# A change to a kernel

A Trainium2 kernel in raw Bass. Each change is traced through the code before it is run; then its result is given, and at the end why.

## The inputs

From the reference program:

~~~python
D_MODEL = 1024
BATCH = 1
SEQ = 256
DEPTH = 1
CHUNK = 64
EPS = 1e-6
D_MIX = D_MODEL
D_A = D_MIX // 2
A_HEADS = 4
A_HEAD_DIM = D_A // A_HEADS
GMLP_BLOCK = 128
D_B = D_MIX - D_A
B_HEADS = 4
B_KEY_DIM = D_B // B_HEADS
B_VAL_DIM = D_B // B_HEADS
D_BK = B_HEADS * B_KEY_DIM
D_BV = B_HEADS * B_VAL_DIM
D_IN = 2 * D_A + 2 * D_BK + 2 * D_BV
N_GROUPS = 4
EXPERTS_PER_GROUP = 8
N_EXPERTS = N_GROUPS * EXPERTS_PER_GROUP
TOP_K_IN_GROUP = 2
D_EXPERT = D_MODEL // 2
MOE_BLOCK = 256
GRID_W = 64
HEAD_DIM = 64
NA_HEADS = 8
NA_WIN_H = 8
NA_WIN_W = 16
GQA_HEADS = 8
GQA_KV_HEADS = 2
Q_BLOCK = 128
ROPE_THETA = 10000.0
PEER_HEADS = 8
PEER_NKEYS = 128
PEER_EXPERTS = PEER_NKEYS * PEER_NKEYS
PEER_QDIM = 256
PEER_HALF = PEER_QDIM // 2
PEER_TOPK = 16
PEER_CHUNK = 128
NA_WIDTH = NA_HEADS * HEAD_DIM
GQA_Q_WIDTH = GQA_HEADS * HEAD_DIM
GQA_KV_WIDTH = GQA_KV_HEADS * HEAD_DIM
IN_WIDTH = sum(IN_SPLITS)
IN_SPLIT_POINTS = tuple(int(p) for p in np.cumsum(IN_SPLITS)[:-1])
def setup_inputs(seed=0):
    out = dict(first_inputs(seed))
    for name, value in second_inputs(seed + 1).items():
        if name != "x":
            out[name + "_2"] = value
    return out
def setup_inputs(seed=0):
    import zlib
    import numpy as np
    out = dict(_drawn_inputs(seed))
    spreads = {}
    factors = {'hgrn_lower_bounds': 3.159,
     'b_group_router': 8.0,
     'b_expert_router': 2.845,
     'gqa_q_norm_g_2': 3.775,
     'gqa_k_norm_g_2': 3.196}
    for name, (base, spread) in spreads.items():
        noise = np.random.default_rng([zlib.crc32(name.encode()), seed]).standard_normal(out[name].shape)
        drawn = base * np.exp(spread * noise) if base else spread * noise
        out[name] = jnp.asarray(drawn.astype(out[name].dtype))
    for name, factor in factors.items():
        out[name] = (out[name] * factor).astype(out[name].dtype)
    return out
~~~

## The kernel

This version passes the check below. Parts that the changes do not touch are left out, as marked.

~~~python
from contextlib import ExitStack
import numpy as np
import concourse.bass as bass
from concourse import mybir
F32 = mybir.dt.float32
F32R = mybir.dt.float32r
U32 = mybir.dt.uint32
I32 = mybir.dt.int32
ALU = mybir.AluOpType
ACT = mybir.ActivationFunctionType
AX_X = mybir.AxisListType.X
P = 128
T = 256
NT = T // P
D = 1024
KD = D // P
EPS = 1e-6
BIG = -3.0e38
HEADS = 4
CHUNK = 64
N_CHUNKS = T // CHUNK
N_GROUPS = 4
N_EXPERTS = 32
PER_GROUP = N_EXPERTS // N_GROUPS
D_EXPERT = 512
SLOTS = 2 * T
BLOCK = 64
BLOCKS_MAX = T // BLOCK
SLOTS_PAD = SLOTS + T
NA_HEADS = 8
DH = 64
GRID_W = 64
KROWS = T // GRID_W
WIN_W = 16
RPB_H, RPB_W = 15, 31
RPB_ROWS = 2 * KROWS - 1
GQA_HEADS = 8
KV_HEADS = 2
N_QK = GQA_HEADS + KV_HEADS
SCALE = DH ** -0.5
PEER_HEADS = 8
NKEYS = 128
TOPK = 16
HP = 2 * PEER_HEADS
RING = 6
CHUNK_COLS = 4096
IN1_ORDER = (3, 2, 5, 4, 1, 0)
CH_OUT1 = 6
CH_MOE = CH_OUT1 + 2
# ... lines 50 to 52 left out
CH_PROJ = CH_IN2 + len(IN2_COLS)
CH_OUT2 = CH_PROJ + 2
CH_WQ = CH_OUT2 + 2
CH_END = CH_WQ + 4
LEAD_SLOT = 1
BLOCK2_SLOTS = (2, 3, 4, 5, 0)
IN1_SLOTS = 4
SPLIT = ([(n, 512) for n in range(6)] + [(CH_IN2 + i, IN2_COLS[i][1]) for i in range(len(IN2_COLS))]
         + [(CH_WQ + i, 512) for i in range(4)])
SPLIT_IN2 = 6
SPLIT_WQ = SPLIT_IN2 + len(IN2_COLS)
CJ = 2
RAW_SLOTS = 3
UNROLL = 6
ROUTING = 16
PEER_CHUNKS = NKEYS // CJ
HK = PEER_HEADS * TOPK
GT = 4
GROUPS = T // GT
HOTS = 4
PAIR = [(0, 0), (0, 1), (0, 2), (1, 0), (1, 1), (1, 2)]
PAIRS = N_EXPERTS // 2
CONST_PARTS = [("ident", P), ("iota", SLOTS), ("window", GRID_W), ("cos", NT * DH), ("sin", NT * DH),
               ("causal", P), ("scanmask", T), ("before", P), ("ones", P), ("group", N_EXPERTS)]
PARAM_PARTS = [("gain1", KD), ("vgain", HEADS), ("lb0", HEADS), ("lb1", HEADS), ("ogain", HEADS),
               ("gain2", KD), ("gain12", KD), ("gain22", KD)]
ROW_PARTS = [("qgain", DH), ("kgain", DH), ("b_s", HEADS * P), ("b_router", N_GROUPS + N_EXPERTS)]
def columns(parts):
    at, out = 0, {}
    for name, n in parts:
        out[name] = (at, at + n)
        at += n
    return out, at
CONST_AT, CONST_N = columns(CONST_PARTS)
PARAM_AT, PARAM_N = columns(PARAM_PARTS)
ROW_AT, ROW_N = columns(ROW_PARTS)
def constants():
    c = np.zeros((P, CONST_N), np.float32)
    def put(name, value):
        a, b = CONST_AT[name]
        c[:, a:b] = value
    p = np.arange(P)
    put("ident", np.eye(P))
    put("causal", (p[:, None] <= p[None, :]) & (p[:, None] // CHUNK == p[None, :] // CHUNK))
    put("scanmask", np.broadcast_to(np.arange(T) % CHUNK != 0, (P, T)))
    put("iota", np.broadcast_to(np.arange(SLOTS), (P, SLOTS)))
    put("before", p[:, None] < p[None, :])
    put("ones", 1.0)
    col = p % GRID_W
    start = np.clip(col - WIN_W // 2, 0, GRID_W - WIN_W)
    key = np.arange(GRID_W)
    inside = (key[None, :] >= start[:, None]) & (key[None, :] < start[:, None] + WIN_W)
    put("window", np.where(inside, 0.0, BIG))
    sec, nf = DH // 2, DH // 4
    t = np.arange(T)
    inv = np.float32(10000.0) ** (-np.arange(nf, dtype=np.float32) / np.float32(nf))
    ang_r = (t // GRID_W).astype(np.float32)[:, None] * inv[None, :]
    ang_c = (t % GRID_W).astype(np.float32)[:, None] * inv[None, :]
    cos = np.concatenate([np.cos(ang_r), np.cos(ang_r), np.cos(ang_c), np.cos(ang_c)], 1)
    sin = np.concatenate([-np.sin(ang_r), np.sin(ang_r), -np.sin(ang_c), np.sin(ang_c)], 1)
    put("cos", cos.reshape(NT, P, DH).transpose(1, 0, 2).reshape(P, NT * DH))
    put("sin", sin.reshape(NT, P, DH).transpose(1, 0, 2).reshape(P, NT * DH))
    put("group", np.broadcast_to(np.arange(N_EXPERTS) // PER_GROUP, (P, N_EXPERTS)))
    return c
def build(nc, dram, out):
    with ExitStack() as ctx:
        place = [16512]
        def keep(name, shape, dt=F32):
            n = 4
            for s in shape[1:]:
                n *= s
            t = nc.alloc_sbuf_tensor_at(name, shape, dt, offset=place[0])
            place[0] += (n + 31) // 32 * 32
            return t
        ARENA = 229344 - 176 * 1024
        ACTS = ARENA + RING * 16384
        def at(name, shape, offset, dt=F32):
            return nc.alloc_sbuf_tensor_at(name, shape, dt, offset=offset)
        def acts(name, shape, kib, dt=F32):
            return at(name, shape, ACTS + int(kib * 1024), dt)
        h = keep("h", [P, NT, D])
        NT_AT = place[0]
        nT = keep("nT", [P, KD, T])
        param = keep("param", [P, PARAM_N])
        rows_qk = keep("rows_qk", [P, ROW_AT["b_s"][0]])
        stat_ss = keep("stat_ss", [P, NT])
        stat_ms = keep("stat_ms", [P, NT])
        stat_sd = keep("stat_sd", [P, NT])
        stat_rs = keep("stat_rs", [P, NT])
        const = keep("const", [P, CONST_N])
        DEAD_AT = place[0] - 4 * (CONST_N - CONST_AT["causal"][0])
        rows = keep("rows", [P, ROW_N - ROW_AT["b_s"][0]])
        w_router = keep("w_router", [P, KD, N_GROUPS + N_EXPERTS])
        def c(name):
            a, b = CONST_AT[name]
            return const[:, a:b]
        def pr(name, i):
            a = PARAM_AT[name][0]
            return param[:, a + i:a + i + 1]
        def prs(name):
            a, b = PARAM_AT[name]
            return param[:, a:b]
        def row(name):
            a, b = ROW_AT[name]
            first = ROW_AT["b_s"][0]
            return rows_qk[:, a:b] if b <= first else rows[:, a - first:b - first]
        ident = c("ident")
        ring = [at(f"ring{s}", [P, CHUNK_COLS], ARENA + 16384 * s) for s in range(RING)]
        def ring8(s):
            return ring[s][:, :].rearrange("p (k f) -> p k f", k=8)
        ring_rest = [at(f"ring_rest{s}", [P, CHUNK_COLS], ARENA + 16384 * s, F32R) for s in range(RING)]
        def ring_rest8(s):
            return ring_rest[s][:, :].rearrange("p (k f) -> p k f", k=8)
        def ring4(s):
            return ring[s][:, :].rearrange("p (k f) -> p k f", k=4)
        half_lead1 = [at(f"half_lead1{b}", [P, CHUNK_COLS // 2], ARENA + 16384 * IN1_SLOTS + 8192 * b, F32R) for b in range(2)]
        half_lead2 = [at(f"half_lead2{b}", [P, CHUNK_COLS // 2], ARENA + 16384 * LEAD_SLOT + 8192 * b, F32R) for b in range(2)]
        nT_hi1 = at("nT_hi1", [P, KD, T], ARENA + 16384 * (IN1_SLOTS + 1), F32R)
        nT_hi = at("nT_hi", [P, KD, T], DEAD_AT, F32R)
        nT_lo = at("nT_lo", [P, KD, T], NT_AT, F32R)
        xhat = acts("xhat", [P, NT, D], 0)
        mixT = acts("mixT", [P, 8, T], 0)
        hF = acts("hF", [P, HEADS, T], 8)
        hK = acts("hK", [P, HEADS, T], 12)
        hB = acts("hB", [P, HEADS, T], 16)
        hD1 = acts("hD1", [P, HEADS, T], 20)
        hD2 = acts("hD2", [P, HEADS, T], 24)
        hEB = acts("hEB", [P, HEADS, T], 28)
        hQ = acts("hQ", [P, HEADS, T], 32)
        hQE = acts("hQE", [P, HEADS, T], 36)
        hQO = acts("hQO", [P, HEADS, T], 40)
        hI = acts("hI", [P, NT, 512], 44)
        hKL = acts("hKL", [P, NT, HEADS, P], 48)
        hSC = acts("hSC", [P, NT, HEADS, P], 52)
        hS = acts("hS", [P, N_CHUNKS - 1, HEADS, P], 56)
        hG = acts("hG", [P, HEADS, T], 62)
        mU = acts("mU", [P, HEADS, T], 66)
        mV = acts("mV", [P, NT, 512], 70)
        mSQ = acts("mSQ", [P, NT, 512], 74)
        hON = acts("hON", [P, NT, 512], 16)
        w_sT = acts("w_sT", [P, HEADS, P], 78)
        lbd = keep("lbd", [P, HEADS])
        lb = keep("lb", [P, HEADS])
        omlb = keep("omlb", [P, HEADS])
        vss = keep("vss", [P, NT * HEADS])
        vrs = keep("vrs", [P, NT * HEADS])
        oss = keep("oss", [P, NT * HEADS])
        ors = keep("ors", [P, NT * HEADS])
        pick_slot = acts("pick_slot", [P, NT, SLOTS], 8, F32R)
        xhat_lead = acts("xhat_lead", [P, NT, D], 52, F32R)
        xhat_rest = acts("xhat_rest", [P, NT, D], 60, F32R)
        pick_wt = acts("pick_wt", [P, NT, SLOTS], 12)
        pick_tmp = acts("pick_tmp", [P, NT, SLOTS], 16)
        xs = acts("xs", [P, KD, SLOTS_PAD], 20)
        x_blk = [acts(f"x_blk{j}", [P, KD, BLOCK], 4 + 2 * j) for j in range(2)]
        x_two = [acts(f"x_two{j}", [P, KD, 2 * BLOCK], (16, 0)[j], F32R) for j in range(2)]
        w_lead = [acts(f"w_lead{b}", [P, 4, 512], 52 + 8 * b, F32R) for b in range(2)]
        hid = [acts(f"hid{j}", [BLOCK, D_EXPERT], 44 + 2 * j) for j in range(2)]
        upv = [acts(f"upv{j}", [BLOCK, D_EXPERT], 68 + 2 * j) for j in range(2)]
        hT = [acts(f"hT{j}", [P, 4, BLOCK], 48 + j) for j in range(2)]
        y_blk = [acts(f"y_blk{j}", [BLOCK, D], 8 + 4 * j) for j in range(2)]
        slot_wt = acts("slot_wt", [P, SLOTS // P, T], 72)
        y_rows = acts("y_rows", [P, SLOTS // P, D], 20)
        gain_row = acts("gain_row", [P, D], 76)
        NE = N_GROUPS + N_EXPERTS
        lg = keep("lg", [P, NT, NE])
        g8 = keep("g8", [P, NT, 8])
        gm8 = keep("gm8", [P, NT, 8])
        gi8 = keep("gi8", [P, NT, 8], U32)
# ... lines 222 to 242 left out
        y_sorted = nc.dram_tensor("y_sorted", (SLOTS_PAD, D), F32, kind="Internal").ap()
        QK = N_QK * DH
# ... lines 245 to 263 left out
        rpb_wide = nc.dram_tensor("rpb_wide", (GRID_W, NA_HEADS, RPB_ROWS, GRID_W), F32, kind="Internal").ap()
# ... lines 265 to 287 left out
        WORK = ARENA + 40960
# ... lines 289 to 296 left out
        A = at("A", [P, NKEYS, T], ARENA + 3 * 16384)
# ... lines 298 to 302 left out
        bank = [ctx.enter_context(nc.psum_tensor(f"bank{i}", [P, 512], F32)) for i in range(8)]
        def sem(name):
            return ctx.enter_context(nc.semaphore(name))
        x_in = sem("x_in")
        const_in = sem("const_in")
        rows_in = sem("rows_in")
        ws_in = sem("ws_in")
        ring_full = [sem(f"ring_full{s}") for s in range(RING)]
        h_ready = sem("h_ready")
        stat_sum = sem("stat_sum")
        stat_mean = sem("stat_mean")
        stat_root = sem("stat_root")
        xhat_ready = sem("xhat_ready")
        xhat_turned = sem("xhat_turned")
# ... lines 317 to 415 left out
        paT_ready = sem("paT_ready")
        ya_done = sem("ya_done")
        ya_ready = sem("ya_ready")
        sb_done = sem("sb_done")
        tb_ready = sem("tb_ready")
        eb_ready = sem("eb_ready")
        pb_ready = sem("pb_ready")
        pb_turned = sem("pb_turned")
        pbT_ready = sem("pbT_ready")
        yb_done = sem("yb_done")
        yb_ready = sem("yb_ready")
        branch_done = sem("branch_done")
        merged_ready = sem("merged_ready")
        out2_done = sem("out2_done")
        keys_in = sem("keys_in")
        query_done = sem("query_done")
        query_act = sem("query_act")
        query_dve = sem("query_dve")
        score_done = sem("score_done")
        score_ready = sem("score_ready")
        routed = sem("routed")
        best_exp = sem("best_exp")
        gates_ready = sem("gates_ready")
        route_turned = sem("route_turned")
        route_ready = sem("route_ready")
        raw_full = [sem(f"raw_full{s}") for s in range(RAW_SLOTS)]
        chunk_used = sem("chunk_used")
        act_ready = sem("act_ready")
        lead_ready = sem("lead_ready")
        rest_ready = sem("rest_ready")
        hid_hi_ready = sem("hid_hi_ready")
        hid_lo_ready = sem("hid_lo_ready")
        hot_ready = sem("hot_ready")
        cur_ready = sem("cur_ready")
        hot_j_ready = sem("hot_j_ready")
        gates_done = sem("gates_done")
        gated = sem("gated")
        gain_f_in = sem("gain_f_in")
        out_ready = sem("out_ready")
        def chain(eng, s):
            n = [0]
            def link(ins):
                n[0] += 1
                ins.then_inc(s, 1)
                eng.wait_ge(s, n[0])
            return link
        def slot_of(n):
            if n < CH_MOE:
                return n % IN1_SLOTS
            return n % RING if n < CH_IN2 else BLOCK2_SLOTS[(n - CH_IN2) % len(BLOCK2_SLOTS)]
        def former(n):
            return max([i for i in range(n) if slot_of(i) == slot_of(n)], default=CH_OUT1 - 1)
        def landed(n):
            return 16 * sum(slot_of(i) == slot_of(n) for i in range(n + 1))
        def ring_wait(eng, n):
            eng.wait_ge(ring_full[slot_of(n)], landed(n))
        def chunk_read(n):
            if n < CH_OUT1:
                return proj_done, 2 * (n + 1)
            if n < CH_MOE:
                return out1_done, 2 * (n - CH_OUT1 + 1)
            if n < CH_IN2:
                pair, i = divmod(n - CH_MOE, RING)
                j, kind = PAIR[i]
                if kind == 2:
                    return down_done, 2 * (2 * pair + j + 1)
                return w_used, 2 * (2 * pair + j) + kind + 1
            if n < CH_PROJ:
                i = n - CH_IN2
                return (p2_done, (2, 3, 5, 7, 9)[i]) if i < 5 else (gate2_done, 2 * (i - 4))
            if n < CH_OUT2:
                return branch_done, 7 + n - CH_PROJ
            if n < CH_WQ:
                return out2_done, 2 * (n - CH_OUT2 + 1)
            return query_done, 2 * (n - CH_WQ + 1)
        def quad(t):
            return t[:, :].rearrange("p (m n) -> p m n", m=4)
        def spread(ap, shape):
            return ap.broadcast_to(shape)
        H_COUNT = [0, 4, 8, 10, 14, 18]
        def act_stats(act, n):
            if n == 0:
                act.wait_ge(x_in, 16)
            else:
                act.wait_ge(h_ready, H_COUNT[n])
            for t in range(NT):
                act.activation(xhat[:, t, :], h[:, t, :], ACT.Square,
                               accum_out=stat_ss[:, t:t + 1]).then_inc(stat_sum, 1)
            act.wait_ge(stat_mean, n + 1)
            act.activation(stat_sd[:, :], stat_ms[:, :], ACT.Sqrt).then_inc(stat_root, 1)
        def dve_stats(dve, link, n):
            dve.wait_ge(stat_sum, NT * (n + 1))
            dve.tensor_scalar(stat_ms[:, :], stat_ss[:, :], 1.0 / D, EPS, ALU.mult, ALU.add).then_inc(stat_mean, 1)
            dve.wait_ge(stat_root, n + 1)
            link(dve.reciprocal(stat_rs[:, :], stat_sd[:, :]))
        def dve_xhat(dve):
            for t in range(NT):
                dve.tensor_scalar(xhat[:, t, :], h[:, t, :], stat_rs[:, t:t + 1], None,
                                  ALU.mult).then_inc(xhat_ready, 1)
        def pe_turn(pe, m):
            pe.wait_ge(xhat_ready, NT * (m + 1))
            for b in range(4):
                for k in (2 * b, 2 * b + 1):
                    for t in range(NT):
                        last = pe.transpose(bank[b][:, (k % 2) * T + t * P:(k % 2) * T + (t + 1) * P],
                                            xhat[:, t, k * P:(k + 1) * P], ident)
                last.then_inc(xhat_turned, 1)
        def act_nT(act, m, gain):
            for b in (0, 2):
                act.wait_ge(xhat_turned, 4 * m + b + 1)
                for k in (2 * b, 2 * b + 1):
                    last = act.activation(nT[:, k, :], bank[b][:, (k % 2) * T:(k % 2 + 1) * T], ACT.Copy,
                                          scale=pr(gain, k))
                last.then_inc(nT_act, 1)
        def dve_nT(dve, m, gain):
            for b in (1, 3):
                dve.wait_ge(xhat_turned, 4 * m + b + 1)
                for k in (2 * b, 2 * b + 1):
                    last = dve.tensor_scalar(nT[:, k, :], bank[b][:, (k % 2) * T:(k % 2 + 1) * T], pr(gain, k),
                                             None, ALU.mult)
                last.then_inc(nT_dve, 1)
        def wait_nT(eng, m):
            eng.wait_ge(nT_act, 4 + 2 * m)
            eng.wait_ge(nT_dve, 4 + 2 * m)
        SPLIT_TURN = {0: 0, 2: 6, 3: 10}
        def act_nT_lead(act, m, gain, nT_hi):
            for b in range(4):
                act.wait_ge(xhat_turned, 4 * m + b + 1)
                for k in (2 * b, 2 * b + 1):
                    last = act.activation(nT_hi[:, k, :], bank[b][:, (k % 2) * T:(k % 2 + 1) * T], ACT.Copy,
                                          scale=pr(gain, k))
                last.then_inc(nT_act, 1)
        def dve_nT_rest(dve, m, gain, nT_hi):
            for b in range(4):
                dve.wait_ge(nT_act, SPLIT_TURN[m] + b + 1)
                for k in (2 * b, 2 * b + 1):
                    last = dve.scalar_tensor_tensor(nT_lo[:, k, :], bank[b][:, (k % 2) * T:(k % 2 + 1) * T], pr(gain, k),
                                                    nT_hi[:, k, :].bitcast(F32), ALU.mult, ALU.subtract)
                last.then_inc(nT_dve, 1)
        def wait_nT_split(pe, m):
            pe.wait_ge(nT_act, SPLIT_TURN[m] + 4)
            pe.wait_ge(nT_dve, SPLIT_TURN[m] + 4)
        def half_view(tile, i, half):
            width = SPLIT[i][1]
            first = 0 if half is None else 4 * half * width
            return tile[:, first:first + 4 * width].rearrange("p (k f) -> p k f", k=4)
        def half_lead(i, half):
            return half_view((half_lead1 if i < SPLIT_IN2 else half_lead2)[half], i, None)
        def act_half(act, i, half):
            n, chunk = 2 * i + half, SPLIT[i][0]
            ring_wait(act, chunk)
            if n >= 2:
                act.wait_ge(half_hi_used, n - 1)
                act.wait_ge(half_rest, n - 1)
            act.activation(half_lead(i, half), half_view(ring[slot_of(chunk)], i, half), ACT.Copy).then_inc(half_hi, 1)
        def pool_half(pool, i, half):
            slot = slot_of(SPLIT[i][0])
            pool.wait_ge(half_hi, 2 * i + half + 1)
            pool.tensor_tensor(half_view(ring_rest[slot], i, half), half_view(ring[slot], i, half),
                               half_lead(i, half).bitcast(F32), ALU.subtract).then_inc(half_rest, 1)
        def pe_half(pe, i, half, outs, done):
            rest_in = half_view(ring_rest[slot_of(SPLIT[i][0])], i, half)
            lead_in = half_lead(i, half)
            x_hi = nT_hi1 if i < SPLIT_IN2 else nT_hi
            def product(dst, by_channel, tile, w, x, k, start, stop):
                part = slice(tile * P, (tile + 1) * P)
                if by_channel:
                    return pe.matmul(dst, w[:, k, part], x[:, 4 * half + k, :], start=start, stop=stop)
                return pe.matmul(dst, x[:, 4 * half + k, part], w[:, k, :], start=start, stop=stop)
            pe.wait_ge(half_hi, 2 * i + half + 1)
            begins = True
            for dst, by_channel, tile, ends in outs:
# ... lines 588 to 599 left out
        def pe_columns(pe, dst, s, m):
            for k in range(KD):
                last = pe.matmul(dst, ring8(s)[:, k, m * P:(m + 1) * P], nT[:, k, :],
                                 start=(k == 0), stop=(k == KD - 1))
            return last
        def pe_rows(pe, dst, s, t, width=512):
            w = ring[s][:, 0:KD * width].rearrange("p (k f) -> p k f", k=KD)
            for k in range(KD):
                last = pe.matmul(dst, nT[:, k, t * P:(t + 1) * P], w[:, k, :],
                                 start=(k == 0), stop=(k == KD - 1))
            return last
        def pair_fill(pair, i):
            return 16 * pair + landed(CH_MOE + i)
        W_SLOT = [(CH_MOE + i) % RING for i in range(RING)]
        GATHER_BANK = [0, 1, 2, 3, 6, 7, 0, 1]
        IN1_BANK = [4, 5, 6, 7, 0, 1, 2, 3, 4, 5, 6, 7]
        OUT1_BANK = [5, 6, 7, 0]
        QUERY_BANK = [4, 5, 6, 7, 0, 1, 2, 3]
        def fill(i, at_n):
            return 16 * (at_n // RAW_SLOTS + 1) + 16 * (UNROLL // RAW_SLOTS) * i
        BRANCH_BANK = [(0, 1, 2, 3), (5, 6, 7, 4)]
        block = ctx.enter_context(nc.Block())
        @block.sync
        def _(sp):
            def load(n, src, cols=CHUNK_COLS, k=8):
                if n >= IN1_SLOTS:
                    sp.wait_ge(*chunk_read(former(n)))
                dst = ring[slot_of(n)][:, 0:cols].rearrange("p (k f) -> p k f", k=k)
                sp.dma_start(dst, src).then_inc(ring_full[slot_of(n)], 16)
            sp.dma_start(h[:, :, :], dram["x"].rearrange("(t p) d -> p t d", p=P)).then_inc(x_in, 16)
            sp.dma_start(const[:, :], dram["const"]).then_inc(const_in, 16)
            sp.dma_start(param[:, :], dram["param"]).then_inc(const_in, 16)
# ... lines 632 to 649 left out
            for i in range(RPB_ROWS):
                first = (RPB_H // 2 - (KROWS - 1) + i) * RPB_W + RPB_W // 2
                src = bass.AP(rpb.tensor, first, [[RPB_H * RPB_W, NA_HEADS], [-1, GRID_W], [1, GRID_W]])
                sp.dma_start(rpb_wide[:, :, i, :].rearrange("c a d -> a c d"), src).then_inc(rpb_spread, 16)
            sp.wait_ge(h_ready, 4)
            sp.dma_start(gain_row[:, :], dram["final_gain"].broadcast_to([P, D])).then_inc(gain_in, 16)
            def expert_source(i, pair):
                j, kind = PAIR[i]
                e = 2 * pair + j
                if kind == 2:
                    return dram["w_down"][bass.ds(e, 1)].rearrange("e (k p) f -> p (e k) f", p=P), 4
                w = dram["w_gate"] if kind == 0 else dram["w_up"]
                return w[bass.ds(e, 1)].rearrange("e (k p) f -> p (e k) f", p=P), 8
            for i in range(RING):
                src, k = expert_source(i, 0)
                load(CH_MOE + i, src, k=k)
            with sp.Fori(1, PAIRS) as pair:
                for i, (j, kind) in enumerate(PAIR):
                    s = (CH_MOE + i) % RING
                    if kind == 2:
                        sp.wait_ge(down_done, 4 * pair + 2 * j - 2)
                    else:
                        sp.wait_ge(w_used, 4 * pair + 2 * j + kind - 3)
                    src, k = expert_source(i, pair)
# ... lines 674 to 692 left out
            for i in range(4):
                load(CH_WQ + i, dram["w_q"][:, i * 512:i * 512 + 512].rearrange("(k p) f -> p k f", p=P))
            sp.wait_ge(h_ready, H_COUNT[4])
            sp.dma_start(keysT[:, :, :], dram["keysT"].rearrange("c (a n) -> c a n", n=NKEYS)).then_inc(keys_in, 16)
            def stream(slot, table, chunk):
                sp.dma_start(raw[slot][:, :], dram[table][bass.ds(chunk, 1)].rearrange("e p f -> p (e f)")).then_inc(raw_full[slot], 16)
# ... lines 699 to 701 left out
            def stream_next(n, slot, table):
                sp.wait_ge(chunk_used, n - RAW_SLOTS + 1)
                stream(slot, table, n if table == "u" else n - PEER_CHUNKS)
            turns = PEER_CHUNKS // RAW_SLOTS
            with sp.Fori(1, turns) as i:
                for slot in range(RAW_SLOTS):
                    stream_next(i * RAW_SLOTS + slot, slot, "u")
            for n in range(turns * RAW_SLOTS, (turns + 1) * RAW_SLOTS):
                stream_next(n, n % RAW_SLOTS, "u" if n < PEER_CHUNKS else "v")
            with sp.Fori(turns + 1, 2 * PEER_CHUNKS // RAW_SLOTS) as i:
                for slot in range(RAW_SLOTS):
# ... lines 713 to 721 left out
        def _(pool):
# ... lines 723 to 729 left out
            for i in range(SPLIT_IN2):
                for half in range(2):
                    pool_half(pool, i, half)
            pool.wait_ge(h_ready, 4)
            pool.memset(xs[:, :, SLOTS:], 0.0).then_inc(xs_zero, 1)
            pool.wait_ge(xhat_lead_ready, 1)
            pool.tensor_tensor(xhat_rest[:, :, :], xhat[:, :, :], xhat_lead[:, :, :].bitcast(F32),
                               ALU.subtract).then_inc(xhat_rest_ready, 1)
            pool.wait_ge(xs_act, KD // 2)
# ... lines 739 to 743 left out
                def many_copies(e, peeled):
                    first = pool.value_load(starts_i[0:1, bass.ds(e, 1)], min_val=0, max_val=SLOTS)
                    for b in range(BLOCKS_MAX):
                        if b or not peeled:
                            pool.wait_ge(many_up, e * BLOCKS_MAX + b)
                        pool.tensor_copy(x_blk[0][:, :, :], xs[:, :, bass.ds(first + b * BLOCK, BLOCK)]).then_inc(x_ready, 1)
# ... lines 750 to 753 left out
                def expert_input(e, j, peeled):
                    first = pool.value_load(starts_i[0:1, bass.ds(e, 1)], min_val=0, max_val=SLOTS)
                    pool.tensor_copy(x_blk[j][:, :, :], xs[:, :, bass.ds(first, BLOCK)]).then_inc(x_ready, 1)
                    if not peeled:
                        pool.wait_ge(w_used, 2 * e - 2)
                    pool.wait_ge(x_hi_ready, e + 1)
                    pool.tensor_tensor(x_two[j][:, :, BLOCK:], x_blk[j][:, :, :], x_two[j][:, :, 0:BLOCK].bitcast(F32),
                                       ALU.subtract).then_inc(x_lo_ready, 1)
# ... lines 762 to 772 left out
            def pool_rest(n, at_n):
                slot, b = at_n % RAW_SLOTS, at_n % 2
                pool.wait_ge(lead_ready, n + 1)
                pool.tensor_tensor(rest[slot][:, :], raw[slot][:, :], lead[b][:, :].bitcast(F32),
                                   ALU.subtract).then_inc(rest_ready, 1)
# ... lines 778 to 784 left out
            def weigh_hot(g, b):
                pool.tensor_copy(cur_g[:, b, :], bestT[:, bass.ds(g * GT, GT)]).then_inc(cur_ready, 1)
                pool.wait_ge(cur_ready, g + 1)
                pool.wait_ge(hot_ready, g + 1)
                pool.tensor_tensor(hot[b][:, 1, :, :], hot[b][:, 1, :, :],
                                   spread(cur_g[:, b, :].unsqueeze(2), [P, GT, NKEYS]), ALU.mult).then_inc(hot_j_ready, 1)
# ... lines 791 to 794 left out
        def _(act):
# ... lines 796 to 836 left out
            act.wait_ge(v_ms, 1)
            act.activation(vrs[:, :], vss[:, :], ACT.Sqrt).then_inc(v_sd, 1)
            act.wait_ge(vh_ready, 1)
            for t in range(NT):
                act.wait_ge(o_done, t + 1)
                act.activation(mSQ[:, t, :], bank[t][:, :], ACT.Square).then_inc(o_sq, 1)
            act.wait_ge(o_ms, 1)
            act.activation(ors[:, :], oss[:, :], ACT.Sqrt).then_inc(o_sd, 1)
            act_stats(act, 1)
            act_nT(act, 1, "gain2")
            act.activation(xhat_lead[:, :, :], xhat[:, :, :], ACT.Copy).then_inc(xhat_lead_ready, 1)
            act.wait_ge(gneg_ready, 1)
            for t in range(NT):
                act.activation(gex[:, t, :], lg[:, t, 0:N_GROUPS], ACT.Exp, bias=gneg[:, t:t + 1],
                               accum_out=gsum[:, t:t + 1]).then_inc(gsum_ready, 1)
            act.wait_ge(eneg_ready, 1)
            for t in range(NT):
# ... lines 854 to 888 left out
                def split_lead(e, pair, j, kind, peeled):
                    slot = W_SLOT[3 * j + kind]
                    act.wait_ge(ring_full[slot], pair_fill(pair, 3 * j + kind))
                    for half in range(2):
                        n = 4 * e + 2 * kind + half
                        if kind or not peeled:
                            act.wait_ge(w_lead_used, n - 1)
                            act.wait_ge(w_rest_ready, n - 1)
                        act.activation(w_lead[half][:, :, :], ring8(slot)[:, 4 * half:4 * half + 4, :],
                                       ACT.Copy).then_inc(w_lead_ready, 1)
                def low(e, j, kind):
                    act.wait_ge(w_used, 2 * e + kind + 1)
                    act.activation((hid, upv)[kind][j][:, :], bank[2 * kind + j][BLOCK:P, :],
                                   ACT.Copy).then_inc((gate_low, up_low)[kind], 1)
                def silu(e, j):
                    act.wait_ge(gate_sum, e + 1)
                    act.activation(hid[j][:, :], hid[j][:, :], ACT.Silu).then_inc(sil_ready, 1)
                def turned(e, j):
                    act.wait_ge(hid_turned, e + 1)
                    act.activation(hT[j][:, :, :].rearrange("p f s -> p (f s)"), bank[4 + j][:, 0:4 * BLOCK],
                                   ACT.Copy).then_inc(hT_ready, 1)
                def copy_store(e, pair, j, peeled):
                    act.wait_ge(down_done, 2 * e + 1)
                    if not peeled:
                        act.wait_ge(y_stored, 16 * e - 16)
                    act.activation(y_blk[j][:, 0:512], bank[6][0:BLOCK, :], ACT.Copy).then_inc(y_act, 1)
                    first = act.value_load(starts_i[0:1, bass.ds(e, 1)], min_val=0, max_val=SLOTS)
                    act.wait_ge(y_act, e + 1)
                    act.wait_ge(y_dve, e + 1)
                    if j or not peeled:
                        act.wait_ge(y_stored, 16 * e)
                    act.dma_start(y_sorted[bass.ds(first, BLOCK)], y_blk[j][:, :]).then_inc(y_stored, 16)
                def expert_scalar(e, pair, j, peeled, former_peeled):
                    act.wait_ge(x_ready, e + 1)
                    act.activation(x_two[j][:, :, 0:BLOCK], x_blk[j][:, :, :], ACT.Copy).then_inc(x_hi_ready, 1)
                    split_lead(e, pair, j, 0, peeled and j == 0)
                    if not peeled:
                        copy_store(e - 2, pair - 1, j, former_peeled)
                    split_lead(e, pair, j, 1, False)
                    if j or not peeled:
                        turned(e - 1, 1 - j)
                    low(e, j, 0)
                    silu(e, j)
                    low(e, j, 1)
# ... lines 933 to 954 left out
            for t in range(NT):
                act.wait_ge(p2_done, t + 1)
                act.activation(qk_sq[:, t, 0:512], bank[4 + t][:, :], ACT.Square)
                act.activation(qk[:, t, 0:512], bank[4 + t][:, :], ACT.Copy).then_inc(p2_act, 1)
            act.wait_ge(p2_done, 3)
            kv = bank[6][:, :].rearrange("p (t f) -> p t f", t=NT)
            act.activation(qk_sq[:, :, 512:], kv[:, :, 0:KV_HEADS * DH], ACT.Square)
            act.activation(qk[:, :, 512:], kv[:, :, 0:KV_HEADS * DH], ACT.Copy)
            act.activation(vb[:, :, :], kv[:, :, KV_HEADS * DH:], ACT.Copy).then_inc(p2_act, 1)
            for half in range(2):
                act_half(act, SPLIT_IN2 + 3, half)
            act.wait_ge(qk_ms, 1)
            act.activation(qk_rs[:, :], qk_ss[:, :], ACT.Sqrt).then_inc(qk_sd, 1)
            for half in range(2):
                act_half(act, SPLIT_IN2 + 4, half)
# ... lines 970 to 979 left out
            for i in range(NA_HEADS):
                act.wait_ge(ta_ready, i + 1)
                for t in range(NT):
                    act.activation(prob_a[:, t, :], prob_a[:, t, :], ACT.Exp, bias=top_a[:, t:t + 1],
                                   accum_out=sum_a[:, t:t + 1]).then_inc(ea_ready, 1)
                act.wait_ge(tb_ready, i + 1)
                if i:
                    act.wait_ge(pb_turned, i)
                for t in range(NT):
                    act.activation(prob_b[:, t, :], bank[1][:, t * T:(t + 1) * T], ACT.Exp, bias=top_b[:, t:t + 1],
                                   scale=SCALE, accum_out=sum_b[:, t:t + 1]).then_inc(eb_ready, 1)
                if i % 2:
                    dst = sga if i < 4 else sgb
                    for b in range(2):
                        use = i - 1 + b
# ... lines 995 to 1025 left out
            def act_column(n, at_n):
                act.wait_ge(chunk_used, n + 1)
                dst = A[:, bass.ds(n * CJ, CJ), :].rearrange("p j t -> p (j t)")
                act.activation(dst, bank[4 + at_n % 2][:, :], ACT.Gelu).then_inc(act_ready, 1)
            def act_lead(n, at_n, loaded):
                slot, b = at_n % RAW_SLOTS, at_n % 2
                act.wait_ge(raw_full[slot], loaded)
                act.activation(lead[b][:, :], raw[slot][:, :], ACT.Copy).then_inc(lead_ready, 1)
# ... lines 1034 to 1050 left out
        def _(pe):
# ... lines 1052 to 1054 left out
            def whole(i, outs, done):
                for half in range(2):
                    pe_half(pe, i, half, outs, done)
            for n, part in enumerate(IN1_ORDER):
# ... lines 1059 to 1063 left out
                if part in (4, 1):
                    outs = [(bank[banks[t]][:, :], False, t, True) for t in range(NT)]
                else:
                    outs = [(bank[banks[m // 2]][:, (m % 2) * T:(m % 2 + 1) * T], True, m, m % 2 == 1) for m in range(4)]
                whole(n, outs, proj_done)
# ... lines 1069 to 1091 left out
            for pair in range(2):
                if pair:
                    pe.wait_ge(state_ready, 1)
                dst = bank[7 if pair == 0 else 4]
                for g in (2 * pair, 2 * pair + 1):
                    for t in range(NT):
# ... lines 1098 to 1101 left out
            for t in range(NT):
                pe.wait_ge(sc_masked, t + 1)
                pe.wait_ge(qk_ready, 5)
                pe.wait_ge(state_ready, 1 if t == 0 else 3)
                for hd in range(HEADS):
                    dst = bank[t][:, hd * P:(hd + 1) * P]
# ... lines 1108 to 1164 left out
            def expert_in(dst, w, block_in):
                for k in range(KD):
                    last = pe.matmul(dst[0:BLOCK, :], block_in[:, k, :], ring8(w)[:, k, :],
                                     start=(k == 0), stop=(k == KD - 1))
                return last
            def expert_turn(dst, hidden):
                for f in range(4):
                    last = pe.matmul(dst[:, f * BLOCK:(f + 1) * BLOCK], hidden[:, f * P:(f + 1) * P],
                                     ident[0:BLOCK, 0:BLOCK], start=True, stop=True)
                return last
            def expert_out(half, w, hidden_t):
                for f in range(4):
                    last = pe.matmul(bank[6 + half][0:BLOCK, :], hidden_t[:, f, :],
                                     ring4(w)[:, f, half * 512:(half + 1) * 512], start=(f == 0), stop=(f == 3))
                return last
# ... lines 1180 to 1205 left out
            with pe.Else():
                def product(e, j, kind, peeled):
# ... lines 1208 to 1211 left out
                    for ready, used in ((w_lead_ready, w_lead_used), (w_rest_ready, w_used)):
                        for half in range(2):
                            pe.wait_ge(ready, 4 * e + 2 * kind + half + 1)
                            rows = slice(4 * half, 4 * half + 4)
                            part = w_lead[half] if ready is w_lead_ready else ring_rest8(W_SLOT[3 * j + kind])[:, rows, :]
                            for k in range(4):
                                last = pe.matmul(bank[2 * kind + j][:, :], x_two[j][:, 4 * half + k, :], part[:, k, :],
# ... lines 1219 to 1222 left out
                def turn(e, j, peeled):
                    pe.wait_ge(hid_ready, e + 1)
                    if not peeled:
                        pe.wait_ge(hT_ready, e - 1)
                    expert_turn(bank[4 + j], hid[j]).then_inc(hid_turned, 1)
                def down(e, pair, j, first):
                    pe.wait_ge(ring_full[W_SLOT[3 * j + 2]], pair_fill(pair, 3 * j + 2))
                    pe.wait_ge(hT_ready, e + 1)
                    for half in range(2):
                        if not first:
                            pe.wait_ge((y_act, y_dve)[half], e)
                        expert_out(half, W_SLOT[3 * j + 2], hT[j]).then_inc(down_done, 1)
# ... lines 1235 to 1290 left out
            def scores(dst, qT, kT, key_pair, i):
                part = slice((i % 2) * DH, (i % 2) * DH + DH)
                for t in range(NT):
                    last = pe.matmul(dst[:, t * T:(t + 1) * T], qT[part, i // 2, t * P:(t + 1) * P], kT[part, key_pair, :],
                                     start=True, stop=True)
                return last
            def turn_probs(dst, prob):
                for k in range(NT):
                    for t in range(NT):
                        last = pe.transpose(dst[:, k * T + t * P:k * T + (t + 1) * P], prob[:, t, k * P:(k + 1) * P], ident)
                return last
            def weigh(dst, v, first, prob_t):
                for k in range(NT):
                    last = pe.matmul(dst, v[:, k, first:first + DH], prob_t[:, k, :], start=(k == 0), stop=(k == NT - 1))
                return last
            def both_scores(i):
                scores(bank[0], qaT, kaT, i // 2, i).then_inc(sa_done, 1)
                scores(bank[1], qbT, kbT, i // 4, i).then_inc(sb_done, 1)
# ... lines 1309 to 1368 left out
            def bank_free(n, peeled):
                if not peeled or n >= 2:
                    pe.wait_ge(act_ready, n - 1)
            def columns_of(tile, table):
                if table == "u":
                    return tile[:, :].rearrange("p (k j i) -> p k j i", k=KD, j=CJ)
                return tile[:, :].rearrange("p (j d) -> p j d", j=CJ)
# ... lines 1376 to 1406 left out
            def gate_products(g, b, peeled):
                pe.wait_ge(hot_j_ready, g + 1)
                if not peeled:
                    pe.wait_ge(gated, g - HOTS + 1)
                for t in range(GT):
                    last = pe.matmul(bank[4 + b][:, t * NKEYS:(t + 1) * NKEYS], hot[b][:, 0, t, :], hot[b][:, 1, t, :],
                                     start=True, stop=True)
                last.then_inc(gates_done, 1)
# ... lines 1415 to 1447 left out
        def _(dve):
# ... lines 1449 to 1471 left out
            def chunks(tile):
                return tile[:, :, :].rearrange("p a (n s) -> p (a n) s", s=CHUNK)
# ... lines 1474 to 1489 left out
                def pick(tile):
                    return tile[:, :, :].rearrange("p a (n e s) -> p (a n) e s", e=2, s=CHUNK)[:, :, odd, :]
# ... lines 1492 to 1516 left out
            for g in range(HEADS):
                dve.wait_ge(mixed_done, g // 2 + 1)
                src = bank[7 if g < 2 else 4][:, (g % 2) * T:(g % 2 + 1) * T].rearrange("p (t i) -> p t i", t=NT)
                bias = spread(row("b_s")[:, g * P:(g + 1) * P].unsqueeze(1), [P, NT, P])
                dst = mixT[:, g, :].rearrange("p (t i) -> p t i", t=NT)
# ... lines 1522 to 1536 left out
            for half in range(2):
                for t in range(NT):
                    dve.wait_ge(out1_done, 2 * half + t + 1)
                    dst = h[:, t, half * 512:(half + 1) * 512]
                    dve.tensor_tensor(dst, bank[OUT1_BANK[2 * half + t]][:, :], dst, ALU.add).then_inc(h_ready, 1)
            dve_stats(dve, link, 1)
            dve_xhat(dve)
# ... lines 1544 to 1611 left out
                def many_vector(e, peeled):
                    for b in range(BLOCKS_MAX):
                        n = e * BLOCKS_MAX + b
                        dve.wait_ge(many_up, n + 1)
                        dve.wait_ge(sil_ready, n + 1)
                        dve.tensor_tensor(hid[0][:, :], bank[2][0:BLOCK, :], hid[0][:, :], ALU.mult).then_inc(hid_ready, 1)
                        dve.wait_ge(many_down, 2 * n + 2)
                        if b or not peeled:
                            dve.wait_ge(many_stored, 16 * n)
                        dve.tensor_copy(y_blk[0][:, 512:], bank[7][0:BLOCK, :]).then_inc(y_dve, 1)
# ... lines 1622 to 1625 left out
                def split_rest(e, j, kind):
                    slot = W_SLOT[3 * j + kind]
                    for half in range(2):
                        part = slice(4 * half, 4 * half + 4)
                        dve.wait_ge(w_lead_ready, 4 * e + 2 * kind + half + 1)
                        dve.tensor_tensor(ring_rest8(slot)[:, part, :], ring8(slot)[:, part, :],
                                          w_lead[half][:, :, :].bitcast(F32), ALU.subtract).then_inc(w_rest_ready, 1)
                def total(e, j, kind):
                    dve.wait_ge((gate_low, up_low)[kind], e + 1)
                    dst = (hid, upv)[kind][j]
                    return dve.tensor_tensor(dst[:, :], bank[2 * kind + j][0:BLOCK, :], dst[:, :],
                                             ALU.add).then_inc((gate_sum, up_sum)[kind], 1)
                def copy(e, j, peeled):
                    dve.wait_ge(down_done, 2 * e + 2)
                    if not peeled:
                        dve.wait_ge(y_stored, 16 * e - 16)
                    dve.tensor_copy(y_blk[j][:, 512:], bank[7][0:BLOCK, :]).then_inc(y_dve, 1)
                def expert_vector(e, j, peeled, former_peeled):
                    split_rest(e, j, 0)
                    if not peeled:
                        copy(e - 2, j, former_peeled)
                    split_rest(e, j, 1)
                    total(e, j, 0)
                    total(e, j, 1)
                    dve.wait_ge(up_sum, e + 1)
                    dve.wait_ge(sil_ready, e + 1)
                    dve.tensor_tensor(hid[j][:, :], hid[j][:, :], upv[j][:, :], ALU.mult).then_inc(hid_ready, 1)
# ... lines 1653 to 1661 left out
            for use in range(4):
                half, t = divmod(use, NT)
                dve.wait_ge(moe_done, use + 1)
                dst = h[:, t, half * 512:(half + 1) * 512]
                dve.tensor_tensor(dst, bank[use][:, :], dst, ALU.add).then_inc(h_ready, 1)
            dve_stats(dve, link, 2)
            dve.wait_ge(gain_in, 16)
            for t in range(NT):
                dve.scalar_tensor_tensor(h[:, t, :], h[:, t, :], stat_rs[:, t:t + 1], gain_row[:, :],
                                         ALU.mult, ALU.mult).then_inc(h_ready, 1)
            dve_stats(dve, link, 3)
            dve_xhat(dve)
            dve_nT_rest(dve, 2, "gain12", nT_hi)
            def halves(ap, half):
                return ap.rearrange("p (s e f) -> p s e f", s=2, e=2)[:, :, half, :]
            dve.wait_ge(h_ready, H_COUNT[3])
            for i, gain in enumerate(("qgain", "kgain")):
                for t in range(NT):
# ... lines 1680 to 1756 left out
            for half in range(2):
                for t in range(NT):
                    dve.wait_ge(out2_done, 2 * half + t + 1)
                    dst = h[:, t, half * 512:(half + 1) * 512]
                    dve.tensor_tensor(dst, bank[2 * half + t][:, :], dst, ALU.add).then_inc(h_ready, 1)
            dve_stats(dve, link, 4)
            dve_xhat(dve)
# ... lines 1764 to 1768 left out
            def best_of(views):
                for lo in (0, 8):
                    for score, value, _ in views:
                        last = dve.max(value[:, lo:lo + 8], score)
                    link(last)
                    for score, value, place in views:
                        last = dve.max_index(place[:, lo:lo + 8], value[:, lo:lo + 8], score)
                    link(last)
                    if lo == 0:
                        for score, value, _ in views:
                            last = dve.match_replace(score, value[:, 0:8], score, BIG)
                        link(last)
# ... lines 1781 to 1786 left out
            def half_of(tile, t, half):
                return tile[:, t, :, :].rearrange("p (a e) k -> p a e k", e=2)[:, :, half, :]
# ... lines 1789 to 1813 left out
            def lead_of(dst, src):
                return dve.tensor_copy(dst, src)
            def split_chunk(n, at_n, loaded):
                slot, b = at_n % RAW_SLOTS, at_n % 2
                dve.wait_ge(raw_full[slot], loaded)
                dve.wait_ge(chunk_used, n - 1)
                lead_of(lead[b][:, :], raw[slot][:, :]).then_inc(lead_ready, 1)
                dve.wait_ge(lead_ready, n + 1)
                dve.tensor_tensor(rest[slot][:, :], raw[slot][:, :], lead[b][:, :].bitcast(F32), ALU.subtract).then_inc(rest_ready, 1)
# ... lines 1823 to 1826 left out
            def one_hots(g, b):
                whole = [P, 2, GT, NKEYS]
                dve.tensor_tensor(hot[b][:, :, :, :], spread(c("iota")[:, 0:NKEYS].unsqueeze(1).unsqueeze(1), whole),
                                  spread(ijT[:, :, bass.ds(g * GT, GT)].unsqueeze(3), whole),
                                  ALU.is_equal).then_inc(hot_ready, 1)
            def gate_columns(g, b):
                dve.wait_ge(gates_done, g + 1)
                view = A[:, :, bass.ds(g * GT, GT)]
                dve.tensor_tensor(view, bank[4 + b][:, :].rearrange("p (t j) -> p j t", t=GT), view, ALU.mult).then_inc(gated, 1)
# ... lines 1836 to 1851 left out
            def split_hidden(n, at_n):
                c, b = n - PEER_CHUNKS, at_n % 2
                src = A[:, bass.ds(c * CJ, CJ), :]
                lead_of(hid_hi[b][:, :, :], src).then_inc(hid_hi_ready, 1)
                dve.wait_ge(hid_hi_ready, c + 1)
                dve.tensor_tensor(hid_lo[b][:, :, :], src, hid_hi[b][:, :, :].bitcast(F32), ALU.subtract).then_inc(hid_lo_ready, 1)
            def split_both(n, at_n, loaded):
                split_chunk(n, at_n, loaded)
                split_hidden(n, at_n)
# ... lines 1861 to 1873 left out
            for use in range(4):
                half, t = divmod(use, NT)
                dve.wait_ge(chunk_used, 2 * PEER_CHUNKS)
                dst = h[:, t, half * 512:(half + 1) * 512]
                dve.tensor_tensor(dst, bank[2 * half + t][:, :], dst, ALU.add).then_inc(h_ready, 1)
            dve_stats(dve, link, 5)
            dve.wait_ge(gain_f_in, 16)
# ... lines 1881 to 1886 left out
    def across(a):
        return a.reshape(-1, P).T
# ... lines 1889 to 1918 left out
def kernel(**inputs):
    import concourse.bacc as bacc
    from concourse.bass_utils import run_bass_kernel_spmd
    arrays = layouts(inputs)
    nc = bacc.Bacc("TRN2", target_bir_lowering=False, num_devices=1)
    dram = {k: nc.dram_tensor(f"in_{k}", v.shape, mybir.dt.from_np(v.dtype), kind="ExternalInput").ap()
            for k, v in arrays.items()}
    out = nc.dram_tensor("out", (T, D), F32, kind="ExternalOutput").ap()
    build(nc, dram, out)
    r = run_bass_kernel_spmd(nc, [{f"in_{k}": v for k, v in arrays.items()}], core_ids=[0])
    return r.results[0]["out"].reshape(1, T, D)
~~~

## The check

Each version is built for the chip and then run in the instruction-level simulator with its race detector on. The run must end, and the outputs must be finite and agree with the reference within bounds. A version can fail by a data race, a semaphore race, a deadlock, NaN or inf, wrong values, a read of memory that it has not written, or a refusal by the build. The simulator fills memory that was never written with NaN and refuses most reads of bytes that still belong to an earlier tile.

## Change 1, to the kernel above

~~~diff
--- before.py
+++ after.py
@@ -138,6 +138,7 @@
         stat_ss = keep("stat_ss", [P, NT])
         stat_ms = keep("stat_ms", [P, NT])
         stat_sd = keep("stat_sd", [P, NT])
+        stat_warm = keep("stat_warm", [P, NT])
         stat_rs = keep("stat_rs", [P, NT])
         const = keep("const", [P, CONST_N])
         DEAD_AT = place[0] - 4 * (CONST_N - CONST_AT["causal"][0])
@@ -493,17 +494,26 @@
         def spread(ap, shape):
             return ap.broadcast_to(shape)
         H_COUNT = [0, 4, 8, 10, 14, 18]
+        H_COUNT_0 = [0, 4, 7, 9, 14, 17]
+        OTHER_TABLES = (2, 4, 5)
         def act_stats(act, n):
+            if n in OTHER_TABLES:
+                act.wait_ge(stat_root, n)
+                act.activation(stat_warm[:, :], stat_sd[:, :], ACT.Sqrt)
             if n == 0:
                 act.wait_ge(x_in, 16)
             else:
-                act.wait_ge(h_ready, H_COUNT[n])
-            for t in range(NT):
-                act.activation(xhat[:, t, :], h[:, t, :], ACT.Square,
-                               accum_out=stat_ss[:, t:t + 1]).then_inc(stat_sum, 1)
+                act.wait_ge(h_ready, H_COUNT_0[n])
+            act.activation(xhat[:, 0, :], h[:, 0, :], ACT.Square, accum_out=stat_ss[:, 0:1]).then_inc(stat_sum, 1)
             act.wait_ge(stat_mean, n + 1)
             act.activation(stat_sd[:, :], stat_ms[:, :], ACT.Sqrt).then_inc(stat_root, 1)
         def dve_stats(dve, link, n):
+            if n == 0:
+                dve.wait_ge(x_in, 16)
+            else:
+                dve.wait_ge(h_ready, H_COUNT[n])
+            dve.scalar_tensor_tensor(xhat[:, 1, :], h[:, 1, :], 1.0, h[:, 1, :], ALU.mult, ALU.mult,
+                                     accum_out=stat_ss[:, 1:2]).then_inc(stat_sum, 1)
             dve.wait_ge(stat_sum, NT * (n + 1))
             dve.tensor_scalar(stat_ms[:, :], stat_ss[:, :], 1.0 / D, EPS, ALU.mult, ALU.add).then_inc(stat_mean, 1)
             dve.wait_ge(stat_root, n + 1)
~~~

### Trace

**Step 1. The diff in order.**
- Hunk 1 adds `stat_warm`, [P, 2] fp32, between `stat_sd` and `stat_rs`. It takes 32 bytes and shifts every later `keep` tile.
- Hunk 2a adds `H_COUNT_0 = [0, 4, 7, 9, 14, 17]` and `OTHER_TABLES = (2, 4, 5)`.
- Hunk 2b, `act_stats`: for n in 2, 4, 5 a wait on `stat_root` and a dummy Sqrt into `stat_warm`. The h wait becomes `H_COUNT_0[n]`. ACT squares only tile 0, into `xhat[:, 0, :]` and `stat_ss[:, 0:1]`.
- Hunk 2c, `dve_stats`: a wait on `x_in` or `H_COUNT[n]`, then a DVE square of tile 1 into `xhat[:, 1, :]` and `stat_ss[:, 1:2]`, incrementing `stat_sum`.

**Step 2. Does the shift break an aliased address?**
`NT_AT` is taken before `nT`, so it does not move. `DEAD_AT` is computed after `const` from `place[0]`, so it moves 32 bytes with `const`. CONST_N is 128+512+64+128+128+128+256+128+128+32 = 1632 columns, or 6528 bytes, a multiple of 32, so `DEAD_AT` still lands on "causal". `nT_hi` covers 8192 bytes from there over the same tiles as before, because those tiles moved by the same 32 bytes.

**Step 3. Space below ARENA.**
ARENA is 229344 − 180224 = 49120. From 16512: h 8192, nT 8192, param 192, rows_qk 512, five stats 160, const 6528, rows 2208, w_router 1152, seven small tiles 224, lg 288, and g8, gm8, gi8 192 reach 44352. More `keep` calls may sit in the omitted lines 222 to 242, so the total cannot be formed. The growth is 32 bytes against 4768 bytes left after the printed tiles.

**Step 4. Do the `H_COUNT_0` values cover h tile 0?**
The adds run with `half, t = divmod(use, NT)`, so tile 0 is complete at the third of four.
- n=1: increments 1 to 4. Tile 0 is complete at 3 and the wait is 4.
- n=2: increments 5 to 8. Tile 0 is complete at 7 and the wait is 7.
- n=3: the in-place gain gives 9 for t=0 and 10 for t=1. The wait is 9.
- n=4: increments 11 to 14. Tile 0 is complete at 13 and the wait is 14.
- n=5: increments 15 to 18. Tile 0 is complete at 17 and the wait is 17.

All these increments are attached to DVE instructions. The Trainium skill's PSUM page gives that queue as strict FIFO with updates on completion. At counts 7, 9 and 17 the DVE still writes only `h[:, 1, ...]`, which is disjoint from ACT's read. The later in-place rewrite of `h[:, 0, :]` follows `dve.wait_ge(stat_root, n + 1)`, which follows ACT's Square.

**Step 5. Does the DVE read of its own h need a wait?**
The Trainium skill's VectorE page warns that the drain does not make a same-engine read after write safe. The new code has `dve.wait_ge(h_ready, H_COUNT[n])`: 4, 8, 10, 14, 18. Each equals all increments issued up to that call, so the last write of `h[:, 1, :]` has completed. For n=0, `x_in` at 16 is the full count of the one DMA. Closed.

**Step 6. Can `stat_sum` be met by the wrong increments?**
Each round now gives one from ACT and one from DVE. At n=0 the wait is 2, at n=3 it is 8, and at n=5 it is 12. Could ACT contribute twice? ACT issues its next Square only after `act.wait_ge(stat_mean, n + 1)`, and that increment comes after the DVE passed the wait for `NT * (n + 1)`. No round holds more than two increments, so the wait needs both. It also orders both accumulator columns before the read of `stat_ss`.

**Step 7. Is there a circular wait?**
ACT needs `h_ready` (DVE, issued earlier) or `x_in`. DVE needs its own `h_ready`, then ACT's Square. ACT then needs `stat_mean`, and DVE needs `stat_root`. The dummy Sqrt waits for `stat_root` at n: at n=2 rounds 0 and 1 have given 2, at n=4 four, at n=5 five. Those are ACT's own finished increments. No cycle appears.

**Step 8. The `stat_sd` and `stat_warm` hazards.**
The dummy reads `stat_sd` from the previous round, which the `stat_root` wait completes. The real Sqrt overwrites `stat_sd` only after `stat_mean`, and that depends on the Square queued behind the dummy on ACT's strict FIFO. The DVE reciprocal of the previous round is closed by `link`, and `stat_mean` n+1 follows it. `stat_warm` is read by nobody; its two rewrites are ACT's own, with completed ACT work between them. Its input is a root of a positive mean plus EPS, so no NaN arises.

**Step 9. Who else holds the xhat bytes when they are written?**
xhat covers ACTS 0 to 8 KiB, with tile 0 in 0–4 and tile 1 in 4–8.
- n=1: `mixT` covers the same 8 KiB and out1 matmuls read it. Both engines wait for 4, which follows `out1_done` 4. A wait of 3 on ACT would have been unsafe; the table holds 4.
- n=2: `x_two[1]` is at 0–4 and `x_blk` at 4–8, with readers in the expert stage. With `h_ready` at 7 the fourth combine may still run. Does it read xhat bytes? `y_rows` is at 20–36 and `slot_wt` at 72–76, so the buffers named for it are clear; the lines of `out_products` and `many_scalar` are left out and not guessed at.
- n=3: only earlier squares wrote there, and nothing reads them.
- n=4: both wait for 14, after all `out2_done`.
- n=5: A spans ARENA+48 to +176 KiB and covers xhat at +96 KiB. Every add first waits for `chunk_used` at `2 * PEER_CHUNKS`, so A has been consumed.

**Step 10. Did ACT's queue order hide a dependency that the DVE write now lacks?**
ACT's reads of `x_blk` feed `x_hi_ready`, then the products, then `moe_done`, which the DVE has waited on. ACT's Gelu writes of A precede the gating and the last chunks. `dve_xhat` rewrites tile 1 after the `stat_sum` wait that includes the DVE's own square, and rewrites tile 0 after `stat_root`.

**Step 11. Is the new operand form legal?**
`scalar_tensor_tensor` is used by the passing code with a pointer scalar and PSUM or SBUF inputs; here the scalar is the immediate 1.0. Both tensor inputs are the same SBUF address, hence one start quadrant. The output is fp32 in SBUF. The Trainium skill's VectorE page allows an accumulator output, as an extra read instruction, but does not say which reduction this form takes. A sum gives Σh², matching ACT's accumulator; any other reduction would give wrong values. That is the residual doubt.

**Step 12. Weighing.**
No ordering fault follows from the printed lines. The riskiest access is the DVE write of `xhat[:, 1, :]` over `mixT` at n=1 and over A at n=5, closed by `dve.wait_ge(h_ready, H_COUNT[n])` after `out1_done` and `chunk_used`. The remaining risks are the accumulator's reduction and the unseen `keep` tiles. The forecast is a pass.

Verdict before the run: it passes the check (chance of passing: 87 in 100).

### Result

The version passed the check.

## Why change 1 passed

A near version failed with a data race:

~~~text
RaceCondition: Single-core race (core 0)
WRITE(xhat_80) without proper synchronization with prior op READ(sga_156) which is PE instruction #3058, but this WRITE is only synchronized with PE instructions through #3057.
Prior Instruction I-4798 :  PE Matmult out=[dt.float32@bank3_set:[[512, 128], [1, 512]]] in=[dt.float32@ring4_65_set:[[4096, 128], [1, 512]], dt.float32@sga_156_set+128:[[2048, 128], [1, 128]]] start_tensor_calc=True stop_tensor_calc=False tile_size=(128, 128) tile_position=(0, 0) 
[cut]
~~~

From that version to this one:

~~~diff
--- before.py
+++ after.py
@@ -495,5 +495,5 @@
             return ap.broadcast_to(shape)
         H_COUNT = [0, 4, 8, 10, 14, 18]
-        H_COUNT_0 = [0, 4, 7, 9, 13, 17]
+        H_COUNT_0 = [0, 4, 7, 9, 14, 17]
         OTHER_TABLES = (2, 4, 5)
         def act_stats(act, n):
~~~

The weakest place is ACT's early square at n=4, which writes `xhat[:, 0, :]` when its `h_ready` wait is met. The out2 adds run tile 0, tile 1, tile 0, tile 1, giving `h_ready` 11 to 14. `h[:, 0, :]` is final at 13, so 13 looks sufficient. It covers only the data ACT reads.

The third add waits for `out2_done` 3. The fourth product, for tile 1 and bank 3, may still be reading its input. In the near version, with 13, the message shows this: the xhat write is synchronized only through PE #3057, while #3058 reads `sga` at +128 into bank3 with start set. That is the first matmul of the fourth product. The placement of `sga` is not printed; the message shows that it shares bytes with `xhat`.

With 14, ACT waits for the fourth add, which waited for `out2_done` 4, so every read of `sga` has finished. The old kernel had this through `H_COUNT[4]` = 14. At n=1 the value 4 does the same for `mixT`. At n=2, n=3 and n=5 the smaller values 7, 9 and 17 passed in the simulator.

The deciding rule comes from the code and the message: between engines, the waits ahead of an overwrite must cover earlier readers and writers of the overwritten bytes as well as the writers of the input.

The trace in hindsight. The forecast was right. Step 9 decided it: "both wait for 14, after all `out2_done`", with the same argument for `mixT` at n=1. It did not name `sga`, whose placement is left out. Step 12 ranked the DVE write as riskiest, whereas the near version broke at an xhat write that only ACT's count had loosened.

The pass settles, for the simulator, the doubt in step 11 about the accumulator's reduction, the unseen `keep` tiles of step 3, and the left-out combine lines behind n=2 in step 9. It shows nothing about a chip, which was not run.

To carry over. When a wait is lowered because one tile of the input is ready sooner, check also that the lower count still covers every earlier reader of the bytes the instruction overwrites, including scratch output that shares an address with another buffer.
